# A change to a kernel

A Trainium2 kernel in Tile. Each change is traced through the code before it is run; then its result is given, and at the end why.

## The reference

~~~python
import math
import jax, jax.numpy as jnp
from jax import lax
import numpy as np
D_MODEL = 1024
BATCH = 1
SEQ = 1024
DEPTH = 1
N_ATT_HEADS = 4
ATT_DK = 64
ATT_DV = 2 * ATT_DK
ATT_QK_W = N_ATT_HEADS * 2 * ATT_DK
ATT_V_W = N_ATT_HEADS * ATT_DV
Q_BLOCK = 128
CHUNK = 128
SGU_GROUPS = 4
SGU_GROUP_DIM = 128
SGU_W = SGU_GROUPS * SGU_GROUP_DIM
IN_W = 2 * ATT_QK_W + ATT_V_W + 2 * SGU_W
BRANCH_W = ATT_V_W + SGU_W
N_EXPERTS = 16
CAP_FACTOR = 2
D_FF_EXPERT = 2048
EPS = 1e-6
kernel_name = "hybrid_diffattn_sgu_ec_moe_encoder"
def rms_norm(x, g):
    xf = x.astype(jnp.float32)
    y = xf * lax.rsqrt(jnp.mean(xf * xf, axis=-1, keepdims=True) + EPS)
    return (y * g.astype(jnp.float32)).astype(x.dtype)
def layer_norm(x, g, b):
    xf = x.astype(jnp.float32)
    mu = jnp.mean(xf, axis=-1, keepdims=True)
    xc = xf - mu
    y = xc * lax.rsqrt(jnp.mean(xc * xc, axis=-1, keepdims=True) + EPS)
    return (y * g.astype(jnp.float32) + b.astype(jnp.float32)).astype(x.dtype)
def alibi_slopes(n_heads):
    return jnp.array([2.0 ** (-8.0 * (i + 1) / n_heads) for i in range(n_heads)], dtype=jnp.float32)
def diff_attention(q, k, v, lam, slopes):
    B, S = q.shape[0], q.shape[1]
    nb = S // Q_BLOCK
    q = q * (ATT_DK ** -0.5)
    qb = q.reshape(B, nb, Q_BLOCK, N_ATT_HEADS, 2, ATT_DK).transpose(1, 0, 3, 4, 2, 5)
    kt = k.transpose(0, 2, 3, 1, 4)
    vt = v.transpose(0, 2, 1, 3)
    kpos = jnp.arange(S, dtype=jnp.float32)
    def block(args):
        qblk, start = args
        qpos = start + jnp.arange(Q_BLOCK, dtype=jnp.float32)
        bias = -slopes[:, None, None, None] * jnp.abs(qpos[:, None] - kpos[None, :])
        s = jnp.einsum('bhcqd,bhckd->bhcqk', qblk, kt).astype(jnp.float32) + bias
        p = jax.nn.softmax(s, axis=-1)
        a = p[:, :, 0] - lam * p[:, :, 1]
        return jnp.einsum('bhqk,bhkd->bhqd', a.astype(vt.dtype), vt)
    starts = jnp.arange(nb, dtype=jnp.float32) * Q_BLOCK
    o = lax.map(block, (qb, starts))
    return o.transpose(1, 0, 3, 2, 4).reshape(B, S, N_ATT_HEADS, ATT_DV)
def spatial_gating(u, s, ln_g, ln_b, w_s, b_s):
    B, S, _ = s.shape
    s = layer_norm(s, ln_g, ln_b)
    sc = s.reshape(B, S // CHUNK, CHUNK, SGU_GROUPS, SGU_GROUP_DIM)
    z = jnp.einsum('gts,bcsgd->bctgd', w_s, sc) + b_s.T[None, None, :, :, None]
    return u * z.reshape(B, S, SGU_W)
def expert_choice_ffn(h, w_router, w_gate, w_up, w_down):
    B, S, D = h.shape
    cap = CAP_FACTOR * S // N_EXPERTS
    logits = jnp.einsum('bsd,de->bse', h, w_router).astype(jnp.float32)
    aff = jax.nn.softmax(logits, axis=-1)
    g, idx = lax.top_k(aff.transpose(0, 2, 1), cap)
    xs = jax.vmap(lambda hb, ib: hb[ib])(h, idx)
    a = jnp.einsum('becd,edf->becf', xs, w_gate)
    u = jnp.einsum('becd,edf->becf', xs, w_up)
    y = jnp.einsum('becf,efd->becd', jax.nn.silu(a) * u, w_down)
    y = y * g[..., None].astype(y.dtype)
    return jax.vmap(lambda yb, ib: jnp.zeros((S, D), yb.dtype).at[ib.reshape(-1)].add(yb.reshape(-1, D)))(y, idx)
def setup_inputs(seed: int = 0) -> dict:
    key = jax.random.key(seed)
    ks = jax.random.split(key, 24)
    f32 = jnp.float32
    L, D = DEPTH, D_MODEL
    nrm = lambda k, shape, scale: jax.random.normal(k, shape, f32) * scale
    return {
        "x": jax.random.normal(ks[0], (BATCH, SEQ, D), f32),
        "norm_mix_g": 1.0 + nrm(ks[1], (L, D), 0.02),
        "w_in": nrm(ks[2], (L, D, IN_W), D ** -0.5),
        "w_gate": nrm(ks[3], (L, D, 2 * D), D ** -0.5),
        "b_gate": nrm(ks[4], (L, 2 * D), 0.02),
        "lam_q1": nrm(ks[5], (L, ATT_DK), 0.1),
        "lam_k1": nrm(ks[6], (L, ATT_DK), 0.1),
        "lam_q2": nrm(ks[7], (L, ATT_DK), 0.1),
        "lam_k2": nrm(ks[8], (L, ATT_DK), 0.1),
        "subln_g": 1.0 + nrm(ks[9], (L, ATT_DV), 0.02),
        "sgu_ln_g": 1.0 + nrm(ks[10], (L, SGU_W), 0.02),
        "sgu_ln_b": nrm(ks[11], (L, SGU_W), 0.02),
        "sgu_w": nrm(ks[12], (L, SGU_GROUPS, CHUNK, CHUNK), CHUNK ** -0.5),
        "sgu_b": 1.0 + nrm(ks[13], (L, SGU_GROUPS, CHUNK), 0.02),
        "w_branch": nrm(ks[14], (L, BRANCH_W, D), (BRANCH_W // 2) ** -0.5),
        "w_out": nrm(ks[15], (L, D, D), D ** -0.5),
        "norm_ffn_g": 1.0 + nrm(ks[16], (L, D), 0.02),
        "w_router": nrm(ks[17], (L, D, N_EXPERTS), D ** -0.5),
        "w_e_gate": nrm(ks[18], (L, N_EXPERTS, D, D_FF_EXPERT), D ** -0.5),
        "w_e_up": nrm(ks[19], (L, N_EXPERTS, D, D_FF_EXPERT), D ** -0.5),
        "w_e_down": nrm(ks[20], (L, N_EXPERTS, D_FF_EXPERT, D), D_FF_EXPERT ** -0.5),
        "final_norm_g": 1.0 + nrm(ks[21], (D,), 0.02),
    }
def reference(x, norm_mix_g, w_in, w_gate, b_gate, lam_q1, lam_k1, lam_q2, lam_k2, subln_g,
              sgu_ln_g, sgu_ln_b, sgu_w, sgu_b, w_branch, w_out, norm_ffn_g, w_router,
              w_e_gate, w_e_up, w_e_down, final_norm_g):
    B, S, D = x.shape
    slopes = alibi_slopes(N_ATT_HEADS)
    for l in range(DEPTH):
        h = rms_norm(x, norm_mix_g[l])
        proj = jnp.einsum('bsd,dn->bsn', h, w_in[l])
        o1 = ATT_QK_W
        o2 = o1 + ATT_QK_W
        o3 = o2 + ATT_V_W
        o4 = o3 + SGU_W
        q = proj[..., :o1].reshape(B, S, N_ATT_HEADS, 2, ATT_DK)
        k = proj[..., o1:o2].reshape(B, S, N_ATT_HEADS, 2, ATT_DK)
        v = proj[..., o2:o3].reshape(B, S, N_ATT_HEADS, ATT_DV)
        g_sgu = jax.nn.gelu(proj[..., o3:], approximate=False)
        u, s = g_sgu[..., :SGU_W], g_sgu[..., SGU_W:]
        lambda_init = 0.8 - 0.6 * math.exp(-0.3 * l)
        lam = (jnp.exp(jnp.sum(lam_q1[l].astype(jnp.float32) * lam_k1[l].astype(jnp.float32)))
               - jnp.exp(jnp.sum(lam_q2[l].astype(jnp.float32) * lam_k2[l].astype(jnp.float32)))
               + lambda_init)
        att = diff_attention(q, k, v, lam, slopes)
        att = (rms_norm(att, subln_g[l]) * (1.0 - lambda_init)).reshape(B, S, ATT_V_W)
        sgu = spatial_gating(u, s, sgu_ln_g[l], sgu_ln_b[l], sgu_w[l], sgu_b[l])
        gates = jax.nn.sigmoid(jnp.einsum('bsd,dn->bsn', h, w_gate[l]) + b_gate[l])
        y_att = jnp.einsum('bsc,cd->bsd', att, w_branch[l, :ATT_V_W])
        y_sgu = jnp.einsum('bsc,cd->bsd', sgu, w_branch[l, ATT_V_W:])
        mixed = gates[..., :D] * y_att + gates[..., D:] * y_sgu
        x = x + jnp.einsum('bsd,de->bse', mixed, w_out[l])
        h2 = rms_norm(x, norm_ffn_g[l])
        x = x + expert_choice_ffn(h2, w_router[l], w_e_gate[l], w_e_up[l], w_e_down[l])
    return rms_norm(x, final_norm_g)
_drawn_inputs = setup_inputs
def setup_inputs(seed=0):
    import zlib
    import numpy as np
    out = dict(_drawn_inputs(seed))
    spreads = {}
    factors = {'b_gate': 8.0,
     'lam_q1': 8.0,
     'lam_k2': 3.091,
     'subln_g': 5.011,
     'sgu_ln_g': 6.726,
     'sgu_ln_b': 7.367,
     'sgu_b': 7.644,
     'norm_ffn_g': 4.49,
     'final_norm_g': 2.749}
    for name, (base, spread) in spreads.items():
        noise = np.random.default_rng([zlib.crc32(name.encode()), seed]).standard_normal(out[name].shape)
        drawn = base * np.exp(spread * noise) if base else spread * noise
        out[name] = __import__('jax').numpy.asarray(drawn.astype(out[name].dtype))
    for name, factor in factors.items():
        out[name] = (out[name] * factor).astype(out[name].dtype)
    return out
~~~

## The kernel

This version passes the check below. Parts that the changes do not touch are left out, as marked.

~~~python
import math
from contextlib import ExitStack
import concourse.bass as bass
import concourse.tile as tile
from concourse import mybir
from concourse._compat import with_exitstack
F32 = mybir.dt.float32
F32R = mybir.dt.float32r
BF = mybir.dt.bfloat16
I32 = mybir.dt.int32
AF = mybir.ActivationFunctionType
OP = mybir.AluOpType
AX = mybir.AxisListType
S, D = 1024, 1024
H = 4
E, CAP = 16, 128
EPS = 1e-6
LAMBDA_INIT = 0.2
NSLOT = 32
NEXTRA = 16
POOLC = 768
GSA = (2,) * 10 + (3,) * 3 + (4,) * 3
MSA, ROOM, ROOM0, PF0, PF1, SA0 = 3, 36, 43, 9, 15, 1
WOS = (0, 0, 0, 0, 0, 1, 2, 3)
BGN, BG7, T1, T2, T3 = 4, 3, 2, 2, 4
LAG = 2
FILL = (5, 2, 1, 1) + (1, 0, 1, 0) * 7 + (1, 1, 1, 1, 1)
PU, PS_, PG, PV, PQK, PBS, PBA, PO = 0, 4, 8, 24, 28, 36, 40, 44
NPRE = 52
def slope(h):
    return 2.0 ** (-8.0 * (h + 1) / H)
def f32(ap):
    return ap.bitcast(F32)
@with_exitstack
def block_kernel(ctx, tc, x, wpre, wexp, cols, rows, sguw, out):
    nc = tc.nc
    ctx.enter_context(tc.manual_schedule())
    cst = ctx.enter_context(tc.tile_pool(name="cst", bufs=1))
    big = ctx.enter_context(tc.tile_pool(name="big", bufs=1))
    sml = ctx.enter_context(tc.tile_pool(name="sml", bufs=2))
    pre = ExitStack()
    prp = pre.enter_context(tc.tile_pool(name="prp", bufs=1))
    ext = ExitStack()
    extra = {"pool": ext.enter_context(tc.tile_pool(name="ext0", bufs=1))}
    psp = ctx.enter_context(tc.tile_pool(name="psp", bufs=1, space=bass.MemoryType.PSUM))
    drm = ctx.enter_context(tc.tile_pool(name="drm", bufs=1, space=bass.MemoryType.DRAM))
    def slot(shape, dt, name):
        return big.tile(shape, dt, name=name, tag="s", bufs=NSLOT)
    def slot2(shape, dt, name):
        return extra["pool"].tile(shape, dt, name=name, tag="s2", bufs=NEXTRA)
    def slot3(shape, dt, name):
        return extra["mid"].tile(shape, dt, name=name, tag="s3", bufs=8)
    def pbig(name, shape=(128, 1024)):
        return psp.tile(list(shape), F32, name=name, tag="P", bufs=3)
    def psml(name, shape=(128, 512)):
        return psp.tile(list(shape), F32, name=name, tag="t", bufs=2)
    mm = nc.tensor.matmul
    raw, hi, lo = {}, {}, {}
    state = {"load": 0, "split": 0, "live2": 0}
    where = {0: False, 1: False}
    NPIECE = NPRE + E * 48
    order, place = [], {}
    for j in range(E * 4 + 1):
        if j < E * 4:
            place["gu", j] = NPRE + len(order)
            order += [j * 12 + k for k in range(8)]
        if j > 0:
            place["down", j - 1] = NPRE + len(order)
            order += [(j - 1) * 12 + 8 + k for k in range(4)]
    def load(i):
        in2 = i >= NPRE and state["live2"] < NEXTRA
        state["live2"] += in2
        where[i] = in2
        t = (slot2 if in2 else slot3 if PBS < i < PBA else slot)([128, 1024], F32, "raw")
        src = wpre[i] if i < NPRE else wexp[order[i - NPRE]]
        nc.sync.dma_start(t, src)
        raw[i] = t
    def split(i):
        new = slot3 if PBS < i < PBA else slot
        h = new([128, 1024], F32R, "whi")
        l = new([128, 1024], F32R, "wlo")
        r = raw.pop(i)
        nc.scalar.activation(h, r, AF.Copy)
        nc.vector.tensor_sub(l, r, f32(h))
        hi[i], lo[i] = h, l
        state["live2"] -= where.pop(i)
    def advance(i, sa, ra, end=NPIECE):
        while state["load"] <= min(i + ra, end - 1):
            load(state["load"])
            state["load"] += 1
        while state["split"] <= min(i + sa, end - 1):
            split(state["split"])
            state["split"] += 1
    def stream(i, sa, room):
        while state["split"] <= min(i + sa, NPIECE - 1):
            if state["load"] == state["split"]:
                load(state["load"])
                state["load"] += 1
            split(state["split"])
            state["split"] += 1
        while state["load"] < NPIECE and state["load"] - state["split"] + 2 * (state["split"] - i) < room:
            load(state["load"])
            state["load"] += 1
    def take(i):
        return hi.pop(i), lo.pop(i)
    colt = cst.tile([128, 41 + 128], F32, name="colt")
    nc.gpsimd.dma_start(colt, cols)
    g_mix, b_gate, g_sub, g_ffn = colt[:, 0:8], colt[:, 8:24], colt[:, 24:25], colt[:, 25:33]
    g_fin = colt[:, 161:169]
    w_r = colt[:, 33:161].rearrange("p (k e) -> p k e", k=8)
    ramp = prp.tile([128, 128], F32, name="ramp")
    nc.gpsimd.iota(ramp, pattern=[[1, 128]], base=0, channel_multiplier=-1,
                   allow_small_or_imprecise_dtypes=True)
    ident = cst.tile([128, 128], F32, name="ident")
    nc.vector.tensor_scalar(ident, ramp, 0.0, None, op0=OP.is_equal)
    tri = cst.tile([128, 128], BF, name="tri")
    nc.vector.tensor_scalar(tri, ramp, 0.0, None, op0=OP.is_ge)
    ones_b = cst.tile([128, 128], BF, name="ones_b")
    nc.vector.memset(ones_b, 1.0)
    ones_f = cst.tile([128, 1], F32, name="ones_f")
    nc.vector.memset(ones_f, 1.0)
    slots_f = cst.tile([128, 128], F32, name="slots_f")
    nc.gpsimd.iota(slots_f, pattern=[[1, 128]], base=1, channel_multiplier=0,
                   allow_small_or_imprecise_dtypes=True)
    tabs = prp.tile([128, 1920], F32, name="tabs")
    nc.gpsimd.iota(tabs, pattern=[[1, 1920]], base=-896, channel_multiplier=-1,
                   allow_small_or_imprecise_dtypes=True)
    stat = cst.tile([128, 8, 8], F32, name="stat")
    acc_d = drm.tile([S, D], F32, name="acc_d")
    h2_d = drm.tile([S, D], F32, name="h2_d")
    gate_d = drm.tile([16, 128, 1024], F32, name="gate_d")
    stk_d = drm.tile([15, 128, 1024], F32R, name="stk_d")
    def bcast_row(t, lo_, n):
        nc.gpsimd.dma_start(t, bass.AP(tensor=rows.tensor, offset=rows.offset + lo_, ap=[[0, 128], [1, n]]))
    def rstd_of(dst, ssq, n, eng=None):
        nc.vector.tensor_scalar(dst, ssq, 1.0 / n, EPS, op0=OP.mult, op1=OP.add)
        nc.vector.reciprocal(dst, dst)
        nc.scalar.activation(dst, dst, AF.Sqrt)
    xt = []
    for t in range(8):
        v = slot([128, 1024], F32, "x")
        nc.sync.dma_start(v, x[t * 128:(t + 1) * 128, :])
        xt.append(v)
        if t == 3:
            load(0)
            load(1)
            state["load"] = 2
    hT = [(slot2([128, 1024], F32R, "hTh"), slot2([128, 1024], F32R, "hTl")) for _ in range(8)]
    def norm_x(n):
        for t in range(4 * n, 4 * n + 4):
            j = slot([128, 1024], F32, "junk")
            nc.scalar.activation(j, xt[t], AF.Square, accum_out=stat[:, 0, t:t + 1])
            rstd_of(stat[:, 1, t:t + 1], stat[:, 0, t:t + 1], D)
            nc.vector.tensor_scalar(xt[t], xt[t], stat[:, 1, t:t + 1], None, op0=OP.mult)
    def turn_x(n, k):
        p = psml("pT")
        for j in range(4):
            nc.tensor.transpose(p[:, j * 128:(j + 1) * 128], xt[4 * n + j][:, k * 128:(k + 1) * 128], ident)
        h_, l_ = hT[k][0][:, n * 512:(n + 1) * 512], hT[k][1][:, n * 512:(n + 1) * 512]
        nc.scalar.activation(h_, p, AF.Copy, scale=g_mix[:, k:k + 1])
        nc.vector.scalar_tensor_tensor(l_, p, g_mix[:, k:k + 1], f32(h_), op0=OP.mult, op1=OP.subtract)
    def gemm_k(p, w, n, k):
        ks, ns = slice(k * 128, (k + 1) * 128), slice(n * 512, (n + 1) * 512)
        (wh, wl), (rhh, rhl) = w, hT[k]
        mm(p[:, ns], wh[:, ks], rhh[:, ns], start=(k == 0), stop=False)
        mm(p[:, ns], wh[:, ks], rhl[:, ns], start=False, stop=False)
        mm(p[:, ns], wl[:, ks], rhh[:, ns], start=False, stop=(k == 7))
    def gemm_t(p, w):
        (wh, wl) = w
        for k in range(8):
            ks = slice(k * 128, (k + 1) * 128)
            rhh, rhl = hT[k]
            for a, b, first, last in ((wh, rhh, k == 0, False), (wh, rhl, False, False),
                                      (wl, rhh, False, k == 7)):
                for n in range(2):
                    mm(p[:, n * 512:(n + 1) * 512], a[:, ks], b[:, n * 512:(n + 1) * 512], start=first, stop=last)
    def gemm_n(p, lhs, ws):
        for k in range(8):
            lh, ll = lhs(k)
            wh, wl = ws[k // 2]
            wh, wl = wh[:, (k % 2) * 512:(k % 2 + 1) * 512], wl[:, (k % 2) * 512:(k % 2 + 1) * 512]
            mm(p, lh, wh, start=(k == 0), stop=False)
            mm(p, lh, wl, start=False, stop=False)
            mm(p, ll, wh, start=False, stop=(k == 7))
# ... lines 185 to 187 left out
    def u_out(p):
        u = slot([128, 1024], F32, "uT")
        nc.scalar.activation(u, p, AF.Gelu)
        uT.append(u)
# ... lines 192 to 228 left out
    def col_tok(t):
        return lambda k: (hT[k][0][:, t * 128:(t + 1) * 128], hT[k][1][:, t * 128:(t + 1) * 128])
# ... lines 231 to 233 left out
    for t in range(8):
        p = psml("psn") if t % 2 else pbig("psn", (128, 512))
        v = slot([128, 512], F32, "sn")
        gemm_n(p, col_tok(t), ws)
        nc.scalar.activation(v, p, AF.Gelu, accum_out=stat[:, 2, t:t + 1])
        nc.vector.tensor_scalar(stat[:, 3, t:t + 1], stat[:, 2, t:t + 1], -1.0 / 512, None, op0=OP.mult)
        nc.vector.tensor_scalar(v, v, stat[:, 3, t:t + 1], None, op0=OP.add)
        jk = slot([128, 512], F32, "junk")
        nc.scalar.activation(jk, v, AF.Square, accum_out=stat[:, 4, t:t + 1])
        sn.append(v)
        if t >= 4:
# ... lines 245 to 247 left out
    def norm_s(t):
        nc.vector.scalar_tensor_tensor(sn[t], sn[t], stat[:, 5, t:t + 1], lng[:, 0], op0=OP.mult, op1=OP.mult)
        nc.vector.tensor_add(sn[t], sn[t], lng[:, 1])
    lam = cst.tile([128, 4], F32, name="lam")
    lj = prp.tile([128, 64], F32, name="lj")
    for j in range(2):
        o = 512 + 128 * j
        nc.vector.scalar_tensor_tensor(lj, sgub[:, o:o + 64], 1.0, sgub[:, o + 64:o + 128], op0=OP.mult,
                                       op1=OP.mult, accum_out=lam[:, j:j + 1])
    def gate_block(b):
        advance(PG + b, GSA[b], GSA[b] + 3)
        p = pbig("pg")
        gemm_t(p, take(PG + b))
        g = slot([128, 1024], F32, "gst")
        nc.scalar.activation(g, p, AF.Sigmoid, bias=b_gate[:, b:b + 1])
        nc.gpsimd.dma_start(gate_d[b], g)
    bT = uT
    def spatial(g):
        p = pbig("pz")
        for c in range(8):
            mm(p[:, c * 128:(c + 1) * 128], sn[c][:, g * 128:(g + 1) * 128], swt[:, g, :], start=True, stop=True)
        z = slot([128, 8, 128], F32, "z")
        nc.vector.tensor_tensor(z, p.rearrange("p (c t) -> p c t", c=8),
                                sgub[:, None, g * 128:(g + 1) * 128].to_broadcast([128, 8, 128]), op=OP.add)
        nc.vector.tensor_mul(uT[g], uT[g], z.rearrange("p c t -> p (c t)"))
# ... lines 273 to 301 left out
    def split_b(g):
        bh, bl = slot([128, 1024], F32R, "bh"), slot([128, 1024], F32R, "bl")
        nc.scalar.activation(bh, bT[g], AF.Copy)
        nc.vector.tensor_sub(bl, bT[g], f32(bh))
        bT[g] = None
        bhl.append((bh, bl))
    stk = {}
    for pos, h in enumerate(reversed(range(H))):
        Q = [slot([128, 1024], F32R, f"Q{c}") for c in range(2)]
        K = [slot([128, 1024], F32R, f"K{c}") for c in range(2)]
        LQ = slot([128, 1024], F32R, "LQ")
        LK = slot([128, 1024], F32R, "LK")
        for j, (dst, lw, sc) in enumerate(((Q, LQ, 0.125 / slope(h)), (K, LK, 1.0))):
# ... lines 315 to 317 left out
            for c in range(2):
                r, o = slice(64 * c, 64 * c + 64), slice(64 - 64 * c, 128 - 64 * c)
                nc.scalar.activation(dst[c][r], p[r], AF.Copy, scale=sc)
                nc.vector.scalar_tensor_tensor(lw[r], p[r], sc, f32(dst[c][r]), op0=OP.mult, op1=OP.subtract)
                nc.gpsimd.dma_start(dst[c][o], dst[c][r] if j == 0 else lw[r])
        st = [Q[0], Q[1], K[0], K[1], LQ]
# ... lines 324 to 333 left out
    attp = extra["mid"] = att.enter_context(tc.tile_pool(name="attp", bufs=1))
    oT = []
    steps = [(h, qt) for h in range(H) for qt in range(8)]
    PR, AA, AT, ZZ = {}, {}, {}, {}
    ssq = cst.tile([128, 32], F32, name="ssq")
    zall = cst.tile([128, 2, 32], F32, name="zall")
    def scores(i):
# ... lines 341 to 343 left out
        for c, (Qc, Kc) in enumerate(((Q0, K0), (Q1, K1))):
            p = pbig("pS")
            r = slice(64 * c, 64 * c + 64)
            qs = slice(qt * 128, qt * 128 + 128)
            for n in range(2):
                ns = slice(n * 512, n * 512 + 512)
                mm(p[:, ns], Qc[:, qs], Kc[:, ns], start=True, stop=False)
                mm(p[:, ns], LQ[r, qs], Kc[r, ns], start=False, stop=True)
# ... lines 352 to 354 left out
    def biasmax(i, c):
        h, qt = steps[i]
        if c == 0:
            ZZ[i] = sml.tile([128, 8], F32, name="zz", bufs=4)
        s = slot([128, 1024], F32, "sc")
        nc.vector.tensor_tensor_reduce(s, PR[i][c], tabs[:, 896 - qt * 128:1920 - qt * 128], -slope(h), 3.0e38,
                                       op0=OP.add, op1=OP.min, accum_out=ZZ[i][:, c:c + 1])
        PR[i][c] = s
    def expo(i, c):
        s = PR[i][c]
        nc.scalar.activation(s, s, AF.Exp, bias=ZZ[i][:, c:c + 1], scale=-1.0, accum_out=zall[:, c, i:i + 1])
    def factor(i):
        zz = ZZ[i]
        nc.vector.reciprocal(zz[:, 2:3], zall[:, 1, i:i + 1])
        nc.vector.scalar_tensor_tensor(zz[:, 3:4], zz[:, 2:3], zall[:, 0, i:i + 1], lam[:, 2:3], op0=OP.mult,
                                       op1=OP.mult)
    def weight(i):
        zz = ZZ.pop(i)
        p0, p1 = PR.pop(i)
        a, b = slice(0, POOLC), slice(POOLC, 1024)
        nc.gpsimd.tensor_tensor(p1[:, a], p1[:, a], zz[:, 3:4].to_broadcast([128, POOLC]), op=OP.mult)
        nc.gpsimd.tensor_tensor(p0[:, a], p0[:, a], p1[:, a], op=OP.add)
        nc.vector.scalar_tensor_tensor(p0[:, b], p1[:, b], zz[:, 3:4], p0[:, b], op0=OP.mult, op1=OP.add)
        AA[i] = p0
    def turn(i):
        a = AA[i]
        p = pbig("pA", (128, 8, 128))
        for k in range(8):
            nc.tensor.transpose(p[:, k, :], a[:, k * 128:(k + 1) * 128], ident)
        AA[i] = p
    def a_hi(i):
        qt = steps[i][1]
        if qt % 2 == 0:
            AT[0] = attp.tile([128, 8, 256], F32R, name="aTh", bufs=2)
            AT[1] = attp.tile([128, 8, 256], F32R, name="aTl", bufs=2)
        q2 = (qt % 2) * 128
        nc.scalar.activation(AT[0][:, :, q2:q2 + 128], AA[i], AF.Copy)
    def a_lo(i):
        h, qt = steps[i]
        q2 = (qt % 2) * 128
        nc.vector.tensor_sub(AT[1][:, :, q2:q2 + 128], AA.pop(i), f32(AT[0][:, :, q2:q2 + 128]))
        if qt % 2 == 1:
            for part in range(2):
                todo.append((h, qt // 2, AT[0], AT[1], part))
    todo = []
    OA = {}
# ... lines 401 to 418 left out
    def gate_in(b):
        g = (slot3 if mids[0] else slot)([128, 1024], F32, "gin")
        nc.sync.dma_start(g, gate_d[b])
        return g
    late = []
    mids = [True]
    def flush():
        while late:
            f, *args = late.pop(0)
            f(*args)
    def finish(m, ns, p, dt):
        nc.vector.tensor_mul(m[:, ns], m[:, ns], p)
        if ns.stop == 1024:
            (nc.sync if dt < 6 else nc.gpsimd).dma_start(gate_d[8 + dt], m)
    def branch_b():
        for dt in range(8):
# ... lines 435 to 437 left out
            for n in range(2):
                ns = slice(n * 512, n * 512 + 512)
                p = psml("pys")
                for k in range(4):
# ... lines 442 to 445 left out
                    if k == 1:
                        yield
                late.append((finish, m, ns, p, dt))
                if dt % 2 and n == 0:
                    late.append((advance, PBS + dt // 2 + 1, 0, 1))
                yield
    g_sub8 = cst.tile([128, 1], F32, name="g_sub8")
    nc.vector.tensor_scalar(g_sub8, g_sub, 1.0 - LAMBDA_INIT, None, op0=OP.mult)
    zinv = cst.tile([128, 32], F32, name="zinv")
    ahl = []
    def squares(h):
        sq = slot([128, 1024], F32, "sq")
        nc.scalar.activation(sq, oT[h], AF.Square)
        return sq
    def sumsq(hs, sqs):
        p = pbig("pq", (128, 32))
        for h, sq in zip(hs, sqs):
            for j in range(8):
                mm(p[:, h * 8 + j:h * 8 + j + 1], sq[:, j * 128:(j + 1) * 128], ones_f, start=True,
                   stop=True)
        c = slice(8 * hs[0], 8 * hs[-1] + 8)
        nc.vector.reciprocal(zinv[:, c], zall[:, 0, c])
        nc.vector.tensor_tensor(ssq[:, c], p[:, c], zinv[:, c], op=OP.mult)
        nc.vector.tensor_mul(ssq[:, c], ssq[:, c], zinv[:, c])
        rstd_of(ssq[:, c], ssq[:, c], 128)
        nc.vector.tensor_mul(ssq[:, c], ssq[:, c], zinv[:, c])
    def subln(h):
        ah, al = slot([128, 1024], F32R, "ah"), slot([128, 1024], F32R, "al")
        sq = slot([128, 1024], F32, "sq")
        for n in range(2):
            ns = slice(n * 512, n * 512 + 512)
            p = pbig("pss", (128, 512)) if h < 3 else psml("pss")
            for j in range(4):
                c = h * 8 + n * 4 + j
                nc.tensor.transpose(p[:, j * 128:(j + 1) * 128], ssq[:, c:c + 1].to_broadcast([128, 128]), ident)
            nc.vector.scalar_tensor_tensor(sq[:, ns], oT[h][:, ns], g_sub8, p, op0=OP.mult, op1=OP.mult)
        nc.scalar.activation(ah, sq, AF.Copy)
        nc.vector.tensor_sub(al, sq, f32(ah))
# ... lines 484 to 488 left out
    SQ = {}
    for i in range(-1, n + 2 + LAG):
        if i == -1:
            for _ in range(FILL[0]):
                next(fill, None)
                flush()
        if i + 1 < n:
# ... lines 496 to 504 left out
        for _ in range(FILL[i + 1] if i >= 0 else 0):
            next(fill, None)
        if i + 1 < n:
            biasmax(i + 1, 0)
# ... lines 509 to 527 left out
    for _ in range(4):
        next(fill, None)
        flush()
    sumsq((3,), (sq,))
    for _ in fill:
# ... lines 533 to 539 left out
    extra["pool"] = moe.enter_context(tc.tile_pool(name="ext1", bufs=1))
    srp = moe.enter_context(tc.tile_pool(name="srp", bufs=1))
    mT = [(slot2([128, 8, 128], F32R, "mh"), slot2([128, 8, 128], F32R, "ml")) for _ in range(8)]
    state["live2"] = 16
    def branch_a(p, w, dt, ks):
        for k in ks:
            o = (dt % 2) * 512 + k * 128
            for c, (x_, y_) in enumerate(((0, 0), (0, 1), (1, 0))):
                for n in range(2):
                    ns = slice(n * 512, n * 512 + 512)
                    mm(p[:, ns], w[x_][:, o:o + 128], ahl[k][y_][:, ns], start=(k == 0 and c == 0),
                       stop=(k == 3 and c == 2))
    P, W, G = {}, {}, {}
    def mix(d):
        ga, gb = G[d]
        nc.vector.tensor_mul(ga, ga, P.pop(d))
        (nc.gpsimd if d < 6 else nc.vector).tensor_tensor(ga, ga, gb, op=OP.add)
    def spread(d):
        ga, gb = G.pop(d)
        for t, (mh, ml) in enumerate(mT):
            nc.scalar.activation(mh[:, d, :], ga[:, t * 128:(t + 1) * 128], AF.Copy)
            nc.vector.tensor_sub(ml[:, d, :], ga[:, t * 128:(t + 1) * 128], f32(mh[:, d, :]))
# ... lines 562 to 588 left out
    P = W = None
# ... lines 590 to 592 left out
    wr = cst.tile([128, 8, 16], F32, name="wr")
    nc.vector.tensor_tensor(wr, w_r, g_ffn[:, :, None].to_broadcast([128, 8, 16]), op=OP.mult)
    advance(PO, 7, 7)
    wo = [take(PO + k) for k in range(8)]
    def prefetch(n):
        for _ in range(n):
            load(state["load"])
            state["load"] += 1
    aux = cst.tile([128, 8, 16, 5], BF, name="aux")
    tmp = srp.tile([128, 8, 16], F32, name="auxt")
# ... lines 603 to 606 left out
    affw = srp.tile([128, 8, 32], F32, name="affw")
    nc.vector.memset(affw, 0.0)
    aff = affw[:, :, 0:16]
    theta = cst.tile([16, 1], F32, name="theta")
    sgn = cst.tile([64, 1], F32, name="sgn")
    nc.vector.memset(sgn, -1.0)
    nc.vector.memset(sgn[0:32], 1.0)
    def sort_steps(t, n):
# ... lines 615 to 617 left out
        cur = srp.tile([64, 128], F32, name="row", bufs=2)
        nc.vector.tensor_scalar(cur[:rows_], pt[:rows_], sgn[:rows_] if t == 0 else -1.0, None, op0=OP.mult)
        yield
        dst = srp.tile([64, 128], F32, name="srt", bufs=3)
        for r in range(16):
            yield
            nc.vector.max(dst[:rows_, 8 * r:8 * r + 8], cur[:rows_])
            if r < 15:
                yield
                nx = srp.tile([64, 128], F32, name="srw", bufs=4)
                nc.vector.match_replace(nx[:rows_], dst[:rows_, 8 * r:8 * r + 8], cur[:rows_], -3.0e38)
# ... lines 629 to 631 left out
    def merge_steps(t):
        o = SRT.pop(t)
        if t % 2 and t < 6:
            v = srp.tile([16, 128], F32, name="bit", bufs=4)
            nc.vector.tensor_copy(v, o)
            o = v
            yield
        m = srp.tile([16, 128], F32, name="bit", bufs=4)
        nc.vector.scalar_tensor_tensor(m, o, -1.0, TOP[0], op0=OP.mult, op1=OP.max)
        d = 64 if t < 7 else 0
        while d:
            nx = srp.tile([16, 128], F32, name="bit", bufs=4)
            a = m.rearrange("p (b two d) -> p b two d", two=2, d=d)
            b = nx.rearrange("p (b two d) -> p b two d", two=2, d=d)
            yield
            nc.vector.tensor_tensor(b[:, :, 0], a[:, :, 0], a[:, :, 1], op=OP.max)
            yield
            nc.vector.tensor_tensor(b[:, :, 1], a[:, :, 0], a[:, :, 1], op=OP.min)
            m = nx
            d //= 2
        TOP[0] = m
    SRT, TOP, SG, MG = {}, [None], [], []
    merged = [0]
    def start_sort(t, n):
        g = sort_steps(t, n)
        next(g)
        SG.append(g)
    turn_of = [0]
    def bg(n):
        for _ in range(n):
# ... lines 662 to 670 left out
            of, g = gens[turn_of[0] % len(gens)]
            if next(g, gens) is gens:
                of.remove(g)
    X2, RT = {}, {}
    def load_x(t):
        xr = slot([128, 1024], F32, "xr")
        nc.sync.dma_start(xr, x[t * 128:(t + 1) * 128, :])
        X2[t] = xr
    def out_k(p, t, k, n0, nn):
        mh, ml = mT[t]
        wh, wl = wo[k]
        for a, b, f, l in ((mh, wh, k == 0, False), (mh, wl, False, False), (ml, wh, False, k == 7)):
            for n in range(nn):
                mm(p[:, n * 512:(n + 1) * 512], a[:, k, :], b[:, (n0 + n) * 512:(n0 + n + 1) * 512],
                   start=f, stop=l)
    def route_a(t, h0=0, nh=2):
        xr = X2[t]
        cs = slice(h0 * 512, (h0 + nh) * 512)
        if h0 == 0:
            RT[t] = (slot([128, 8, 128], F32, "xT"), slot([128, 1024], F32, "h2"),
                     sml.tile([128, 8], F32, name="rs", bufs=3))
# ... lines 692 to 695 left out
        if nh == 1:
            nc.scalar.activation(xT[:, 4 * h0:4 * h0 + 4], pt, AF.Copy)
        nc.scalar.activation(h2[:, cs], xr[:, cs], AF.Square, accum_out=rs[:, 6 * h0:6 * h0 + 1])
        if nh == 2:
            nc.scalar.activation(xT, pt, AF.Copy)
        if h0 == 1:
            nc.vector.tensor_add(rs[:, 0:1], rs[:, 0:1], rs[:, 6:7])
        if h0 + nh == 2:
            rstd_of(rs[:, 1:2], rs[:, 0:1], D)
            nc.gpsimd.tensor_tensor(h2, xr, rs[:, 1:2].to_broadcast([128, 1024]), op=OP.mult)
            nc.gpsimd.tensor_tensor(h2, h2, gfb, op=OP.mult)
            nc.gpsimd.dma_start(h2_d[t * 128:t * 128 + 128, :], h2)
    PL = {}
    def logits(t, ks):
        xT = RT[t][0]
        if ks[0] == 0:
            PL[t] = psml("pl", (128, 16))
        for k in ks:
            mm(PL[t], xT[:, k, :], wr[:, k, :], start=(k == 0), stop=(k == 7))
    def route_b(t, n=0):
        rs = RT.pop(t)[2]
        pl = PL.pop(t)
        nc.vector.tensor_reduce(rs[:, 2:3], pl, axis=AX.X, op=OP.max)
        nc.vector.scalar_tensor_tensor(rs[:, 3:4], rs[:, 2:3], -1.0, rs[:, 1:2], op0=OP.mult, op1=OP.mult)
        nc.scalar.activation(aff[:, t, :], pl, AF.Exp, bias=rs[:, 3:4], scale=rs[:, 1:2], accum_out=rs[:, 4:5])
        bg(n)
        nc.vector.reciprocal(rs[:, 5:6], rs[:, 4:5])
        nc.vector.tensor_scalar(aff[:, t, :], aff[:, t, :], rs[:, 5:6], None, op0=OP.mult)
    def store_x(t):
        nc.gpsimd.dma_start(acc_d[t * 128:t * 128 + 128, :], X2[t])
# ... lines 726 to 740 left out
        nc.vector.tensor_add(X2[t], X2[t], p)
        store_x(t)
        state["live2"] -= 2
        prefetch(2)
    P = [pbig("po", (128, 512)) for _ in range(2)]
    for n in range(2):
        for k in range(8):
            if (n, k) == (0, 3):
                route_a(6)
            if (n, k) == (0, 7):
                logits(6, range(8))
                route_b(6, 4)
                nc.scalar.activation(stat[:, 7, 0:1], stat[:, 5, 0:1], AF.Sqrt)
            if (n, k) == (1, 1):
                nc.vector.tensor_add(X2[7][:, 0:512], X2[7][:, 0:512], P[0])
            if (n, k) == (1, 4):
                start_sort(6, 1)
            if (n, k) == (1, 6):
                route_a(7, 0, 1)
            bg(BG7)
            out_k(P[n], 7, k, n, 1)
    nc.vector.tensor_add(X2[7][:, 512:], X2[7][:, 512:], P[1])
    store_x(7)
    logits(7, range(4))
    bg(T1)
    route_a(7, 1, 1)
    bg(T2)
    logits(7, range(4, 8))
    route_b(7, T3)
    start_sort(7, 1)
    while SG or MG or merged[0] < 7:
        bg(1)
    nc.vector.tensor_reduce(theta, TOP[0], axis=AX.X, op=OP.min)
    mT = wo = None
    state["live2"] -= 2
    prefetch(PF1)
    pth = psml("pth", (128, 16))
    nc.tensor.transpose(pth, theta.to_broadcast([16, 128]), ident[:16, :16])
    thbb = pth[:, None, :].to_broadcast([128, 8, 16])
    gt = cst.tile([128, 8, 16], BF, name="gt")
    eq = cst.tile([128, 8, 16], BF, name="eq")
    nc.vector.tensor_tensor(gt, aff, thbb, op=OP.is_gt)
    nc.vector.tensor_tensor(eq, aff, thbb, op=OP.is_equal)
    def prefix(p, m, last, first=True):
        mm(p, tri, m, start=first, stop=False)
        for t in range(1, 8):
            mm(p[:, t:, :], ones_b, m[:, t - 1:t, :].to_broadcast([128, 8 - t, 16]), start=False,
               stop=last and t == 7)
    pg = psml("pc2", (128, 8, 16))
    prefix(pg, gt, True)
    pc = psml("pc", (128, 8, 16))
    for t in range(8):
        mm(pc, ones_b, gt[:, t:t + 1, :].to_broadcast([128, 8, 16]), start=(t == 0), stop=False)
    prefix(pc, eq, True, False)
    nc.vector.tensor_copy(aux[:, :, :, 2], aff)
    nc.vector.tensor_tensor(tmp, aff, aux[:, :, :, 2], op=OP.subtract)
    nc.vector.tensor_copy(aux[:, :, :, 3], tmp)
    nc.vector.tensor_tensor(aux[:, :, :, 4], tmp, aux[:, :, :, 3], op=OP.subtract)
    slotm = cst.tile([128, 8, 16], F32, name="slotm")
    sel = srp.tile([128, 8, 16], F32, name="sel")
    nc.vector.tensor_tensor(slotm, pg, gt, op=OP.mult)
    nc.vector.scalar_tensor_tensor(sel, pc, float(CAP), eq, op0=OP.is_le, op1=OP.mult)
    nc.vector.tensor_tensor(sel, pc, sel, op=OP.mult)
    nc.vector.tensor_add(slotm, slotm, sel)
    IDX, GV, XS, XT, HT, GU = {}, {}, {}, {}, {}, {}
    OH = {}
    def prep(e):
        oh = OH[e] = slot([128, 8, 128], BF, "oh")
        nc.vector.tensor_tensor(oh, slots_f[:, None, :].to_broadcast([128, 8, 128]),
                                slotm[:, :, e:e + 1].to_broadcast([128, 8, 128]), op=OP.is_equal)
    def gather(e):
        oh = OH.pop(e)
        pa = psml("pa", (128, 8))
        for t in range(8):
            mm(pa[:, 0:5], oh[:, t, :], aux[:, t, e, :], start=(t == 0), stop=(t == 7))
        ax = sml.tile([128, 8], F32, name="ax", bufs=3)
        nc.vector.tensor_copy(ax[:, 0:5], pa[:, 0:5])
        idx = sml.tile([128, 1], I32, name="idx", bufs=3)
        nc.vector.scalar_tensor_tensor(idx, ax[:, 0:1], 128.0, ax[:, 1:2], op0=OP.mult, op1=OP.add)
        nc.vector.tensor_add(ax[:, 5:6], ax[:, 2:3], ax[:, 3:4])
        nc.vector.tensor_add(ax[:, 6:7], ax[:, 5:6], ax[:, 4:5])
        xs = slot([128, 1024], F32, "xs")
        nc.gpsimd.indirect_dma_start(out=xs, out_offset=None, in_=h2_d[:, :],
                                     in_offset=bass.IndirectOffsetOnAxis(ap=idx[:, :1], axis=0))
        IDX[e], GV[e], XS[e] = idx, ax[:, 6:7], xs
    def xst(e, parts=(0, 1)):
        if parts[0] == 0:
            XT[e] = slot([128, 8, 128], F32R, "xh"), slot([128, 8, 128], F32R, "xl")
        xh, xl = XT[e]
        for j in parts:
            pt = psml("pxs", (128, 4, 128))
            for k in range(4):
                nc.tensor.transpose(pt[:, k, :], XS[e][:, (4 * j + k) * 128:(4 * j + k + 1) * 128], ident)
            js = slice(4 * j, 4 * j + 4)
            nc.scalar.activation(xh[:, js], pt, AF.Copy)
            nc.vector.tensor_sub(xl[:, js], pt, f32(xh[:, js]))
        if parts[-1] == 1:
            XS.pop(e)
    def gu(e, q, hooks):
        xh, xl = XT[e]
        p = pbig("pgu")
        base = place["gu", e * 4 + q]
        for k in range(8):
            if k in hooks:
                hooks[k]()
            stream(base + k, MSA, ROOM)
            wh, wl = take(base + k)
            for a, b, f, l in ((xh, wh, k == 0, False), (xh, wl, False, False), (xl, wh, False, k == 7)):
                for n in range(2):
                    mm(p[:, n * 512:(n + 1) * 512], a[:, k, :], b[:, n * 512:(n + 1) * 512], start=f, stop=l)
        hh = slot([128, 2, 512], F32, "hh")
        nc.scalar.activation(hh[:, 0], p[:, 0:512], AF.Silu)
        nc.vector.tensor_mul(hh[:, 1], hh[:, 0], p[:, 512:1024])
        HT[e, q] = hh
    Y = {}
    def turn_h(e, q):
        hh = HT[e, q]
        pt = psml("pht", (128, 4, 128))
        for f in range(4):
            nc.tensor.transpose(pt[:, f, :], hh[:, 1, f * 128:(f + 1) * 128], ident)
        ht = slot([128, 2, 4, 128], F32R, "ht")
        nc.scalar.activation(ht[:, 0], pt, AF.Copy)
        nc.vector.tensor_sub(ht[:, 1], pt, f32(ht[:, 0]))
        HT[e, q] = ht
    def down(e, q):
        ht = HT.pop((e, q))
        if q == 0:
            Y[e] = pbig("py")
        p = Y[e]
        base = place["down", e * 4 + q]
        for f in range(4):
            stream(base + f, MSA, ROOM)
            wh, wl = take(base + f)
            st, en = q == 0 and f == 0, q == 3 and f == 3
            for a, b, s_, l in ((0, wh, st, False), (0, wl, False, False), (1, wh, False, en)):
                for n in range(2):
                    mm(p[:, n * 512:(n + 1) * 512], ht[:, a, f, :], b[:, n * 512:(n + 1) * 512],
                       start=s_, stop=l)
        if q == 3 and e < E - 1:
            y = slot([128, 1024], F32, "y")
            nc.scalar.activation(y, p, AF.Copy, scale=GV[e])
            nc.gpsimd.indirect_dma_start(out=acc_d[:, :], out_offset=bass.IndirectOffsetOnAxis(
                ap=IDX[e][:, :1], axis=0), in_=y, in_offset=None, compute_op=OP.add)
            Y.pop(e)
    LAST = []
    def own_rows():
        e = E - 1
        y = slot([128, 1024], F32, "y")
        nc.vector.scalar_tensor_tensor(y, Y[e], GV[e], LAST[0], op0=OP.mult, op1=OP.add)
        j = slot([128, 1024], F32, "fj")
        rs = sml.tile([128, 8], F32, name="rs", bufs=3)
        nc.scalar.activation(j, y, AF.Square, accum_out=rs[:, 0:1])
        yield
        rstd_of(rs[:, 1:2], rs[:, 0:1], D)
        nc.vector.scalar_tensor_tensor(j, y, rs[:, 1:2], LAST[1], op0=OP.mult, op1=OP.mult)
        nc.gpsimd.indirect_dma_start(out=out[:, :], out_offset=bass.IndirectOffsetOnAxis(
            ap=IDX[e][:, :1], axis=0), in_=j, in_offset=None)
    def finals_in():
        gn = slot2([128, 1024], F32, "gn")
        p = pbig("pgn")
        for k in range(8):
            nc.tensor.transpose(p[:, k * 128:(k + 1) * 128], g_fin[:, k:k + 1].to_broadcast([128, 128]), ident)
        nc.scalar.activation(gn, p, AF.Copy)
        own = slot2([128, 1024], F32, "own")
        nc.gpsimd.indirect_dma_start(out=own, out_offset=None, in_=acc_d[:, :],
                                     in_offset=bass.IndirectOffsetOnAxis(ap=IDX[E - 1][:, :1], axis=0))
        LAST.extend((own, gn))
        for t in range(8):
            v = slot2([128, 1024], F32, "fx")
            nc.sync.dma_start(v, acc_d[t * 128:(t + 1) * 128, :])
            LAST.append(v)
    rsf = cst.tile([128, 2, 8], F32, name="rsf")
    def finals_out(ts):
        fx, gn = LAST[2:], LAST[1]
        for t in ts:
            j = slot([128, 1024], F32, "fj")
            nc.scalar.activation(j, fx[t], AF.Square, accum_out=rsf[:, 0, t:t + 1])
        c = slice(ts[0], ts[-1] + 1)
        rstd_of(rsf[:, 1, c], rsf[:, 0, c], D)
        for t in ts:
            nc.vector.scalar_tensor_tensor(fx[t], fx[t], rsf[:, 1, t:t + 1], gn, op0=OP.mult, op1=OP.mult)
            nc.sync.dma_start(out[t * 128:(t + 1) * 128, :], fx[t])
    prep(0)
    gather(0)
    stream(NPRE, SA0, ROOM0)
    xst(0)
    prev = None
    for e in range(E):
        for q in range(4):
            hooks = {}
            if prev:
                hooks[4] = lambda p=prev: turn_h(*p)
            if e + 1 < E:
                hooks.update({0: {1: lambda: prep(e + 1), 6: lambda: gather(e + 1)},
                              2: {6: lambda: xst(e + 1, (0,))},
                              3: {2: lambda: xst(e + 1, (1,))}}.get(q, {}))
            elif q == 3:
                hooks[0] = finals_in
            gu(e, q, hooks)
            if (e, q) == (E - 1, 3):
                stream(NPIECE - 8, 8, ROOM)
            if prev:
                down(*prev)
            prev = (e, q)
    turn_h(*prev)
    finals_out(range(4))
    down(*prev)
    own = own_rows()
    next(own)
    finals_out(range(4, 8))
    for _ in own:
        pass
    moe.close()
def _pack(inputs):
    import numpy as np
    a = {k: np.asarray(v) for k, v in inputs.items()}
    w_in, w_gate, w_br, w_out = a["w_in"][0], a["w_gate"][0], a["w_branch"][0], a["w_out"][0]
    def cols(w):
        return [b.reshape(8, 128, 128).transpose(1, 0, 2).reshape(128, 1024)
                for b in np.split(w, w.shape[1] // 128, axis=1)]
    def wide(w):
        return [w[256 * j:256 * j + 256].reshape(2, 128, 512).transpose(1, 0, 2).reshape(128, 1024)
                for j in range(4)]
    def branch(w):
        v = w.reshape(4, 128, 4, 2, 128).transpose(2, 1, 3, 0, 4)
        return [v[j].reshape(128, 1024) for j in range(4)]
    q, k, v, u, s = (w_in[:, 512 * j:512 * j + 512] for j in range(5))
    qk = [m for pair in list(zip(cols(q), cols(k)))[::-1] for m in pair]
    pre = cols(u) + wide(s) + cols(w_gate) + wide(v) + qk + branch(w_br[512:]) + branch(w_br[:512]) \
        + [w_out[128 * j:128 * j + 128] for j in range(8)]
    wpre = np.stack(pre)
    ex = np.empty((E, 4, 12, 128, 1024), w_out.dtype)
    gate, up, down = a["w_e_gate"][0], a["w_e_up"][0], a["w_e_down"][0]
    ex[:, :, :8, :, :512] = gate.reshape(E, 8, 128, 4, 512).transpose(0, 3, 1, 2, 4)
    ex[:, :, :8, :, 512:] = up.reshape(E, 8, 128, 4, 512).transpose(0, 3, 1, 2, 4)
    ex[:, :, 8:] = down.reshape(E, 4, 4, 128, 1024)
    colv = np.concatenate([a["norm_mix_g"][0].reshape(8, 128).T, a["b_gate"][0].reshape(16, 128).T,
                           a["subln_g"][0].reshape(1, 128).T, a["norm_ffn_g"][0].reshape(8, 128).T,
                           a["w_router"][0].reshape(8, 128, 16).transpose(1, 0, 2).reshape(128, 128),
                           a["final_norm_g"].reshape(8, 128).T], axis=1)
    rowv = np.concatenate([a["sgu_ln_g"][0], a["sgu_ln_b"][0], a["sgu_b"][0].reshape(-1),
                           a["lam_q1"][0], a["lam_k1"][0], a["lam_q2"][0], a["lam_k2"][0],
                           a["norm_ffn_g"][0]])
    sguw = a["sgu_w"][0].transpose(2, 0, 1)
    return [("x", a["x"][0]), ("wpre", wpre), ("wexp", ex.reshape(E * 48, 128, 1024)), ("cols", colv),
            ("rows", rowv), ("sguw", sguw)]
def kernel(**inputs):
    import numpy as _np
    import concourse.bacc as _bacc
    from concourse.bass_utils import run_bass_kernel_spmd as _run
    nc = _bacc.Bacc("TRN2", target_bir_lowering=False, num_devices=1)
    arrays, args = {}, []
    for name, a in _pack(inputs):
        a = _np.ascontiguousarray(a)
        arrays[name] = a
        args.append(nc.dram_tensor(name, a.shape, mybir.dt.from_np(a.dtype), kind="ExternalInput").ap())
    args.append(nc.dram_tensor("out_0", (S, D), F32, kind="ExternalOutput").ap())
    with tile.TileContext(nc) as tc:
        block_kernel(tc, *args)
    r = _run(nc, [arrays], core_ids=[0])
    return r.results[0]["out_0"].reshape(1, S, D)
~~~

## The check

Each version is built for the chip and then run in the instruction-level simulator with its race detector on. The run must end, and the outputs must be finite and agree with the reference within bounds. A version can fail by a data race, a semaphore race, a deadlock, NaN or inf, wrong values, a read of memory that it has not written, or a refusal by the build. The simulator fills memory that was never written with NaN and refuses most reads of bytes that still belong to an earlier tile. Tile gives a tile its slot at its first write; tiles of one tag take their slots in the order in which the code first writes them, while other ready work may be reordered; a deadlock over slots is found when the kernel is built.

## Change 1, to the kernel above

~~~diff
--- before.py
+++ after.py
@@ -22,6 +22,7 @@
 GSA = (2,) * 10 + (3,) * 3 + (4,) * 3
 MSA, ROOM, ROOM0, PF0, PF1, SA0 = 3, 36, 43, 9, 15, 1
 WOS = (0, 0, 0, 0, 0, 1, 2, 3)
+FY = 4
 BGN, BG7, T1, T2, T3 = 4, 3, 2, 2, 4
 LAG = 2
 FILL = (5, 2, 1, 1) + (1, 0, 1, 0) * 7 + (1, 1, 1, 1, 1)
@@ -893,6 +894,7 @@
         yield
         rstd_of(rs[:, 1:2], rs[:, 0:1], D)
         nc.vector.scalar_tensor_tensor(j, y, rs[:, 1:2], LAST[1], op0=OP.mult, op1=OP.mult)
+        yield
         nc.gpsimd.indirect_dma_start(out=out[:, :], out_offset=bass.IndirectOffsetOnAxis(
             ap=IDX[e][:, :1], axis=0), in_=j, in_offset=None)
     def finals_in():
@@ -910,16 +912,15 @@
             nc.sync.dma_start(v, acc_d[t * 128:(t + 1) * 128, :])
             LAST.append(v)
     rsf = cst.tile([128, 2, 8], F32, name="rsf")
-    def finals_out(ts):
-        fx, gn = LAST[2:], LAST[1]
-        for t in ts:
-            j = slot([128, 1024], F32, "fj")
-            nc.scalar.activation(j, fx[t], AF.Square, accum_out=rsf[:, 0, t:t + 1])
-        c = slice(ts[0], ts[-1] + 1)
+    def final_sum(t):
+        j = slot([128, 1024], F32, "fj")
+        nc.scalar.activation(j, LAST[2 + t], AF.Square, accum_out=rsf[:, 0, t:t + 1])
+    def final_out(t):
+        fx, gn = LAST[2 + t], LAST[1]
+        c = slice(t, t + 1)
         rstd_of(rsf[:, 1, c], rsf[:, 0, c], D)
-        for t in ts:
-            nc.vector.scalar_tensor_tensor(fx[t], fx[t], rsf[:, 1, t:t + 1], gn, op0=OP.mult, op1=OP.mult)
-            nc.sync.dma_start(out[t * 128:(t + 1) * 128, :], fx[t])
+        nc.vector.scalar_tensor_tensor(fx, fx, rsf[:, 1, c], gn, op0=OP.mult, op1=OP.mult)
+        nc.sync.dma_start(out[t * 128:(t + 1) * 128, :], fx)
     prep(0)
     gather(0)
     stream(NPRE, SA0, ROOM0)
@@ -943,13 +944,19 @@
                 down(*prev)
             prev = (e, q)
     turn_h(*prev)
-    finals_out(range(4))
+    final_sum(0)
+    for t in range(FY):
+        final_sum(t + 1)
+        final_out(t)
     down(*prev)
     own = own_rows()
     next(own)
-    finals_out(range(4, 8))
-    for _ in own:
-        pass
+    for t in range(FY, 8):
+        if t < 7:
+            final_sum(t + 1)
+        final_out(t)
+        if t >= 6:
+            next(own, None)
     moe.close()
 def _pack(inputs):
     import numpy as np
~~~

### Trace

**Step 1. The diff, hunk by hunk.**
- Hunk 1 adds the constant `FY = 4`. No buffer is touched.
- Hunk 2 adds a second `yield` in `own_rows`, between the write of `j` (tag "s") and the indirect scatter into `out`.
- Hunk 3 splits `finals_out(ts)` into `final_sum(t)` and `final_out(t)`. The first takes one "fj" slot of tag "s" and writes `rsf[:, 0, t]`. The second works on `rsf[:, 1, t:t+1]` and `LAST[2+t]` (tag "s2") and stores `out[t*128:(t+1)*128]`.
- Hunk 4 replaces the tail with two loops around `down(*prev)`, with `next(own, None)` at `t >= 6`.

**Step 2. The tail run by hand.**
`LAST` is `[own, gn, fx0..fx7]`, filled by `finals_in` at hook 0 of `gu(15, 3)`.
- `turn_h(15,3)`, then sum0.
- First loop: t=0 gives sum1, out0; t=1 gives sum2, out1; t=2 gives sum3, out2; t=3 gives sum4, out3.
- `down(15,3)`, then `next(own)` emits `y`, the Square into `j`, and `rs[:, 0:1]`.
- Second loop: t=4 gives sum5, out4; t=5 gives sum6, out5.
- t=6 gives sum7, out6, then `next(own, None)`: `rstd_of(rs[:, 1:2], ...)` and the write of `j`, stopping at the new `yield`.
- t=7 has no sum because of `if t < 7`. It gives out7, then `next(own, None)`, which emits the scatter and ends the generator; the default `None` absorbs the stop.

Is an index skipped or out of range? Sums cover 0..7 once and stores cover 0..7 once. The highest index is `LAST[9]` in a list of 10. The generator has two yields and gets three calls, so the scatter is emitted.

**Step 3. Order of the scatter against the plain stores.**
The 128 tokens of expert 15 may lie in any of the eight row blocks. Each plain store writes those rows without expert 15's share, because `down` scatters into `acc_d` only `if q == 3 and e < E - 1`. The correct rows come from `out=out[:, :]` in `own_rows`, so that write has to land after all eight stores.

Could the scatter be traced at t=6, ahead of the store of rows 896..1023? That would be the case with one `yield`. With the added one, the t=6 call stops before the DMA, and the t=7 call follows `final_out(7)` in the loop body.

Is trace order enough? The stores go from `nc.sync` and the scatter from `nc.gpsimd`. The Trainium skill, "DMA: Bandwidth & Descriptors", states that nothing orders DMAs except a wait on the completion semaphore. That wait comes from Tile, which tracks write-after-write from the access history and generates all semaphores. The scatter names the whole of `out[:, :]`, which overlaps each of the eight row ranges written earlier in the trace. It therefore waits for all eight, and the final writer of those rows is the scatter.

**Step 4. Sum before scale on each `fx`.**
`final_out(t)` overwrites `fx` in place. Is a Square ever traced after that overwrite? Sum t is traced one trip ahead of out t: sum0 before the loop, sum4 at t=3 ahead of out4, sum7 at t=6 ahead of out7. The scaling reads `rsf[:, 1, c]`, which derives from `rsf[:, 0, c]`, the `accum_out` of that same Square. The data chain alone puts the overwrite behind the read.

**Step 5. Columns of `rsf`.**
`rsf` is `[128, 2, 8]` F32. Per partition, `rsf[:, 0, t]` is element t and `rsf[:, 1, t]` is element 8+t. At t=0, ScalarE writes element 1 while VectorE reads element 0 and writes element 8. At t=6 the elements are 7, 6 and 14. The bytes are disjoint, and `rsf` is in SBUF, so no PSUM bank is involved.

Is any column read unwritten? `rstd_of` reads one column, written by `final_sum(t)`, and writes its destination first through `tensor_scalar(dst, ssq, ...)`. The old four-wide calls are gone, and no neighbouring column is read.

**Step 6. Operand legality.**
`rsf[:, 1, c]` with `c = slice(t, t + 1)` is `[128, 1]` F32, equal to the old `rsf[:, 1, t:t + 1]`. It is a valid pointer scalar for `scalar_tensor_tensor`. Both tensor inputs, `fx` and `gn`, start at partition 0. `reciprocal` and the Sqrt get `[128, 1]` SBUF operands at 4-byte offsets. No engine, dtype or memory space changes.

**Step 7. Neighbours on each engine.**
The kernel traces under `tc.manual_schedule()`, so the program order is checked for a cycle.
- ScalarE: Sq0, Sq1, Sqrt0, Sq2, Sqrt1, and on to Sq7, Sqrt6, Sqrt(own), Sqrt7.
- VectorE, per t: `tensor_scalar`, `reciprocal`, then the scaling.

Sqrt0 needs `reciprocal` 0, which needs Sq0; the scaling needs Sqrt0. Every dependency points to an instruction traced earlier. The Trainium skill, "VectorE: DVE Perf Modes", warns that a `[P,1]` value read by the next op on the same engine is stale without a semaphore. These are read-after-write pairs on one tile, for which Tile emits the wait.

Do Square and Sqrt alternating give a missing table entry? The Trainium skill, "ScalarE: Activation LUTs", states that the compiler puts a load before every activation that needs one. The cost is time only.

**Step 8. Slots of tag "s" (32).**
Before `down(15,3)` the old code took four junk tiles and the new one takes five. Each has a single accessor, its Square, so it is free again when that ends and it holds nothing across later work. Live then are `ht`, the split pairs for `down(15,3)` (4 pieces, 8 tiles) and at most `hh` and `xh`/`xl` still draining, well under 32.

`y` and `j` of `own_rows` are held longer: `y` until t=6 and `j` until the scatter. Only three junk tiles (sum5..sum7) are first written in that span, as against four before. Each needs a slot whose readers were traced earlier, so no cycle over slots forms.

Tag "s2" holds the same ten tiles. `rs` is taken once in the tail, with `bufs=3`. No pool grows.

**Step 9. PSUM and the removed drain loop.**
The new functions touch no PSUM. `Y[15]` is read by `own_rows` after `down(15,3)` closes its group with `en`. The removed `for _ in own: pass` carried the rstd, the scaling of `j` and the scatter; step 2 shows all three emitted again. `IDX[15]` and `GV[15]` stay live until their last readers in `own_rows`.

None of the partly left-out functions decides anything here.

**Step 10. Weighing.**
No fault was found. The arithmetic per row is unchanged, every `rsf` column is written before it is read, and slot pressure moves by one short-lived tile. The riskiest access is the scatter into `out[:, :]` against the store of rows 896..1023. It is closed by the added `yield` together with `next(own, None)` standing after `final_out(t)` at t=7. The forecast is that this version passes.

Verdict before the run: it passes the check (chance of passing: 93 in 100).

### Result

The version passed the check.

## Why change 1 passed

A near version gave wrong values:

~~~text
output 0 (1, 1024, 1024): relative error 7.175e-02 (under 2e-2 is asked for); farthest at (0, 971, 507): -5.903675079345703 for 4.737967491149902
~~~

From that version to this one:

~~~diff
--- before.py
+++ after.py
@@ -895,4 +895,5 @@
         rstd_of(rs[:, 1:2], rs[:, 0:1], D)
         nc.vector.scalar_tensor_tensor(j, y, rs[:, 1:2], LAST[1], op0=OP.mult, op1=OP.mult)
+        yield
         nc.gpsimd.indirect_dma_start(out=out[:, :], out_offset=bass.IndirectOffsetOnAxis(
             ap=IDX[e][:, :1], axis=0), in_=j, in_offset=None)
@@ -955,5 +956,5 @@
             final_sum(t + 1)
         final_out(t)
-        if t == 6:
+        if t >= 6:
             next(own, None)
     moe.close()
~~~

The place most exposed is the last write of `out`. `down` scatters into `acc_d` only `if q == 3 and e < E - 1`, so the eight stores in `final_out` write expert 15's tokens without that expert's share. The right rows come from the scatter `out=out[:, :]` in `own_rows`, which must land last.

The deciding rule comes from the code: Tile orders overlapping writes in trace order, so whichever write is traced later wins. The Trainium skill, "DMA: Bandwidth & Descriptors", states that only a wait on the completion semaphore orders two DMAs; Tile generates that wait.

Here the added `yield` stops the t=6 call before the scatter, and `if t >= 6` makes a further call after `final_out(7)`. The scatter follows all eight stores.

The near version had one `yield` and `if t == 6`, so the scatter was traced ahead of `final_out(7)`. That store then overwrote expert 15's rows within 896..1023 with values lacking its share. The message reports finite wrong values, relative error 7.175e-02, farthest at row 971, which lies in block 7 (7·128 = 896). Row 971 is likely one of expert 15's tokens; the message does not name it. The earlier kernel was protected by draining `own` after `finals_out(range(4, 8))`. A chip run: not run.

The trace in hindsight. Step 3 decided it: it named the scatter against the store of rows 896..1023 and said that a single `yield` would trace the scatter too early, which is the near version's failure. Step 2's count, two yields and three calls, holds.

Step 8's counts hold: five junk tiles against four before `down(15,3)`, three against four after `next(own)`, and 8 split tiles for the last 4 pieces. Its total of live "s" tiles is an estimate, not a full count. 

The pass settles, for the simulator, the write-after-write wait in step 3; that the kernel was built shows that no deadlock over slots arose.

To carry over. When a generator's steps are spread through a loop, count its yields against the `next` calls and find the trip on which its last DMA is traced. Where that DMA corrects rows that plain stores also write, it must be traced after every overlapping store.
